# A change to a kernel

A Trainium2 kernel in raw Bass. Each change is traced through the code before it is run; then its result is given, and at the end why.

## The inputs

From the reference program:

~~~python
D_MODEL = 2048
BATCH = 1
SEQ = 256
DEPTH = 1
DEC_BATCH = 8
DEC_SEQ = 8
PAST_LEN = 2048
PAGE_SIZE = 128
D_MIX = 2 * D_MODEL
D_SSM = D_MIX // 2
D_CONV = D_MIX - D_SSM
SSD_HEAD_DIM = 64
SSD_HEADS = D_SSM // SSD_HEAD_DIM
SSD_GROUPS = 4
SSD_REP = SSD_HEADS // SSD_GROUPS
SSD_STATE = 128
SSD_CONV_W = 4
SSD_CHUNK = 128
D_XBC = D_SSM + 2 * SSD_GROUPS * SSD_STATE
CONF_CONV_W = 31
D_FF = 4 * D_MODEL
Z_END = D_SSM
XBC_END = Z_END + D_XBC
DT_END = XBC_END + SSD_HEADS
N_IN = DT_END + 2 * D_CONV
EPS = 1e-6
kernel_name = "hymba_ssd_conformer_sandwich_decoder_step"
_drawn_inputs = setup_inputs
def setup_inputs(seed: int = 0) -> dict:
    key = jax.random.key(seed)
    ks = jax.random.split(key, 24)
    nrm = lambda k, s, sc: jax.random.normal(k, s, jnp.float32) * sc
    dt0 = jnp.exp(jax.random.uniform(ks[8], (DEPTH, SSD_HEADS), jnp.float32) * (math.log(0.1) - math.log(0.001)) + math.log(0.001))
    dt_bias = dt0 + jnp.log(-jnp.expm1(-dt0))
    a_log = jnp.log(jax.random.uniform(ks[9], (DEPTH, SSD_HEADS), jnp.float32, 1.0, 16.0))
    return {
        "x_prompt": nrm(ks[0], (BATCH, SEQ, D_MODEL), 1.0),
        "x_sample": nrm(ks[1], (DEC_BATCH, DEC_SEQ, D_MODEL), 1.0),
        "state_ssm": nrm(ks[2], (DEPTH, DEC_BATCH, SSD_HEADS, SSD_HEAD_DIM, SSD_STATE), 0.3),
        "state_ssd_conv": nrm(ks[3], (DEPTH, DEC_BATCH, SSD_CONV_W - 1, D_XBC), 1.0),
        "state_conformer_conv": nrm(ks[4], (DEPTH, DEC_BATCH, CONF_CONV_W - 1, D_CONV), 0.5),
        "w_in": nrm(ks[5], (DEPTH, D_MODEL, N_IN), D_MODEL ** -0.5),
        "ssd_conv_w": nrm(ks[6], (DEPTH, SSD_CONV_W, D_XBC), SSD_CONV_W ** -0.5),
        "ssd_conv_b": nrm(ks[7], (DEPTH, D_XBC), 0.02),
        "dt_bias": dt_bias,
        "a_log": a_log,
        "d_skip": 1.0 + nrm(ks[10], (DEPTH, SSD_HEADS), 0.1),
        "ssd_norm_w": 1.0 + nrm(ks[11], (DEPTH, D_SSM), 0.05),
        "conf_conv_w": nrm(ks[12], (DEPTH, CONF_CONV_W, D_CONV), CONF_CONV_W ** -0.5),
        "conf_conv_b": nrm(ks[13], (DEPTH, D_CONV), 0.02),
        "conf_norm_w": 1.0 + nrm(ks[14], (DEPTH, D_CONV), 0.05),
        "conf_norm_b": nrm(ks[15], (DEPTH, D_CONV), 0.02),
        "w_out": nrm(ks[16], (DEPTH, D_MIX, D_MODEL), D_MIX ** -0.5),
        "norm_pre_mix": 1.0 + nrm(ks[17], (DEPTH, D_MODEL), 0.05),
        "norm_post_mix": 1.0 + nrm(ks[18], (DEPTH, D_MODEL), 0.05),
        "norm_pre_mlp": 1.0 + nrm(ks[19], (DEPTH, D_MODEL), 0.05),
        "norm_post_mlp": 1.0 + nrm(ks[20], (DEPTH, D_MODEL), 0.05),
        "w_up": nrm(ks[21], (DEPTH, D_MODEL, D_FF), D_MODEL ** -0.5),
        "w_down": nrm(ks[22], (DEPTH, D_FF, D_MODEL), D_FF ** -0.5),
    }
def setup_inputs(seed=0):
    import zlib
    import numpy as np
    out = dict(_drawn_inputs(seed))
    spreads = {}
    factors = {'conf_conv_b': 3.335, 'conf_norm_b': 6.93}
    for name, (base, spread) in spreads.items():
        noise = np.random.default_rng([zlib.crc32(name.encode()), seed]).standard_normal(out[name].shape)
        drawn = base * np.exp(spread * noise) if base else spread * noise
        out[name] = __import__('jax').numpy.asarray(drawn.astype(out[name].dtype))
    for name, factor in factors.items():
        out[name] = (out[name] * factor).astype(out[name].dtype)
    return out
~~~

## The kernel

This version passes the check below. Parts that the changes do not touch are left out, as marked.

~~~python
from contextlib import ExitStack
import numpy as np
import concourse.bass as bass
from concourse import mybir
F32 = mybir.dt.float32
F32R = mybir.dt.float32r
BF16 = mybir.dt.bfloat16
ALU = mybir.AluOpType
ACT = mybir.ActivationFunctionType
ds = bass.ds
P = 128
D = 2048
NT = D // P
SEQ = 256
NB, DS = 8, 8
TOK = SEQ + NB * DS
HEADS, HD, GROUPS, STATE = 32, 64, 4, 128
D_XBC = D + 2 * GROUPS * STATE
NX = D_XBC // P
TAPS, XTAPS = 31, 4
# ... lines 21 to 26 left out
VLEN = PEXT + NB * SEXT
XPEXT = XHALO + SEQ
XSEXT = XHALO + DS
XLEN = XPEXT + NB * XSEXT
VNEW = HALO + NB * DS
XNEW = XHALO + NB * XHALO
R_CONV, R_CB, R_NW, R_NB, R_SSD, R_PREMIX, R_POSTMIX, R_PREMLP, R_POSTMLP, R_XW, R_XB, R_DSKIP = (
    1, 32, 33, 34, 35, 36, 37, 38, 39, 40, 44, 0)
NROW = 45
Q_DT, Q_GLU, Q_XBC, Q_Z, Q_WC, Q_WS, Q_MLP = 0, 1, 17, 29, 37, 45, 53
# ... lines 37 to 43 left out
        self.sem, self.at, self.made = sem, 0, 0
    def inc(self, ins):
        ins.then_inc(self.sem, 1)
        self.at = self.at + 1
# ... lines 48 to 50 left out
        self.top, self.per, self.first = self.at, per, first
        self.at = (i - first) * per + self.top
# ... lines 53 to 55 left out
        self.at = self.top + turns * self.per
def build(nc, x_prompt, x_sample, state_ssm, state_ssd_conv, state_conf, w_in, ssd_conv_w, ssd_conv_b,
# ... lines 58 to 60 left out
    with ExitStack() as ctx:
        def sem(name):
            return ctx.enter_context(nc.semaphore(name))
        slab = ctx.enter_context(nc.sbuf_tensor("slab", [P, 53200], F32, align_bytes=64))
        base = (int(nc.sbuf_base) - 53200 * 4)
        cursor = [0]
        def place(name, shape, dt=F32, at=None):
            size = int(np.prod(shape[1:])) * (2 if dt == BF16 else 4)
            size = -(-size // 32) * 8
            off = cursor[0] if at is None else at
            if at is None:
                cursor[0] += size
            assert off + size <= 53200, (name, off, size)
            return nc.alloc_sbuf_tensor_at(name, shape, dt, offset=base + 4 * off)
# ... lines 75 to 80 stand in the diff
        ar = cursor[0]
        cursor[0] += 22240
        vx = place("vx", [P, NT, VLEN], at=ar)
        xb = place("xb", [P, NX, TOK], at=ar + NT * VLEN)
        zg = place("zg", [P, NT, TOK], at=ar + NT * VLEN + NX * TOK)
# ... lines 86 to 95 left out
        btok = place("btok", [P, 3, P], at=sc + 640)
        bm = place("bm", [P, NB, P], at=sc + 1024)
        xd = place("xd", [P, 3, P], at=sc + 2048)
        xdd = place("xdd", [P, 3, P], at=sc + 2432)
# ... lines 100 to 108 left out
        par = place("par", [P, NT, NROW])
# ... lines 110 to 113 left out
        mean1 = place("mean1", [P, P])
# ... lines 115 to 121 left out
        sqp = place("sqp", [P, TOK], at=cursor[0])
        rb = place("rb", [P, TOK])
        dcol = place("dcol", [HEADS, 2])
        selt = place("selt", [P, 2, HD], BF16)
        sm = cursor[0]
        xs = place("xs", [P, NX, NB * XHALO])
        xe = place("xe", [P, 2, 2, XLEN])
        vst = place("vst", [P, 2, VNEW])
# ... lines 130 to 140 stand in the diff
        dsk = place("dsk", [1, HEADS], at=sm)
        hw = place("hw", [HEADS, 8, TOK], at=ar + 18432)
        hst = place("hst", [96, TOK], at=ar + 18432 + 8 * TOK)
        hb = place("hb", [HEADS, 3, TOK], BF16, at=ar + 18432 + 9 * TOK)
        wgt = place("wgt", [P, 2, TOK], at=sm)
        h0 = place("h0", [P, 2, NB, P], at=sm + 640)
        hout = place("hout", [P, NB, P], at=sm + 2688)
        ecb = place("ecb", [P, 192], at=sm + 3712)
        hts = place("hts", [P, P], at=sm + 3904)
        ysum = place("ysum", [P, TOK], at=sm + 4032)
        gss = place("gss", [P, GROUPS, TOK], at=sm + 4352)
        sq2 = place("sq2", [P, 2, TOK], at=sm)
        acc2 = place("acc2", [P, 2, TOK], at=sm + 640)
        rh = place("rh", [P, 2, TOK], at=sm + 1280)
        hs = place("hs", [P, 2, TOK], at=sm + 1920)
        t4 = place("t4", [P, 4, TOK], at=sm + 2560)
        rb2 = place("rb2", [P, TOK], at=sm + 3840)
        q1 = place("q1", [P, TOK], at=sm + 4160)
# ... lines 159 to 161 left out
        ps = ctx.enter_context(nc.psum_tensor("ps", [P, 8, 512], F32))
        raw_ready = [sem(f"raw_ready{s}") for s in range(4)]
        hi_done, weights_used = sem("hi_done"), sem("weights_used")
        lo_done = [sem(f"lo_done{s}") for s in range(4)]
        ahi_done, act_ready = sem("ahi_done"), sem("act_ready")
        read_act, read_dve = sem("read_act"), sem("read_dve")
# ... lines 168 to 180 left out
        dt_act, dt_dve, dt_trans, dt_ready = sem("dt_act"), sem("dt_dve"), sem("dt_trans"), sem("dt_ready")
        vst_ready, vt_done, vtok_ready, vout = (
            sem("vst_ready"), sem("vt_done"), sem("vtok_ready"), sem("vout"))
        conv_turn, conv_begun, msum_done = sem("conv_turn"), sem("conv_begun"), sem("msum_done")
# ... lines 185 to 192 stand in the diff
        xst_ready, xtile_trans, xd_ready, seg_done, exp_done, mixw_done = (
            sem("xst_ready"), sem("xtile_trans"), sem("xd_ready"), sem("seg_done"), sem("exp_done"),
            sem("mixw_done"))
        h0_in = [sem("h0_in0"), sem("h0_in1")]
        h0_trans, h0t_ready, pstart_done, hts_ready = (
            sem("h0_trans"), sem("h0t_ready"), sem("pstart_done"), sem("hts_ready"))
# ... lines 199 to 216 left out
        def v_prompt(t, n, lo, hi):
            return vx[:, ds(t, n), lo:hi]
        def v_sample(t, n, lo, hi):
            return vx[:, ds(t, n), PEXT:VLEN].rearrange("p n (b j) -> p n b j", b=NB)[:, :, :, lo:hi]
        def v_sample1(t, lo, hi):
            return vx[:, t, PEXT:VLEN].rearrange("p (b j) -> p b j", b=NB)[:, :, lo:hi]
        def seqs(ap):
            return ap.rearrange("p (b j) -> p b j", b=NB)
# ... lines 225 to 232 left out
        def _(sp):
            for c in range(2):
                sp.dma_start(xn[:, c, :], x_prompt[0, c * P:(c + 1) * P, :]).then_inc(x_in[c], 16)
            sp.dma_start(xn[0:NB * DS, 2, :], x_sample.rearrange("b s d -> (b s) d")).then_inc(x_in[2], 16)
# ... lines 237 to 276 left out
        def _(pool):
# ... lines 278 to 311 left out
            pool.affine_select(out=blk[:], in_=blk[:], compare_op=ALU.is_ge, fill=0.0, base=64 + DS - 1,
                               pattern=[[DS, NB]], channel_multiplier=-1).then_inc(consts, 1)
# ... lines 314 to 319 left out
            pool.dma_start(s_cc[0, :, 0:HALO - DS, :], state_conf[0, :, DS:HALO, :]).then_inc(old_rows, 16)
# ... lines 321 to 324 left out
            pool.memset(vx[:, :, 0:HALO], 0.0).then_inc(halo_zero, 1)
# ... lines 326 to 336 left out
            def store_v(i):
                pool.wait_ge(vtok_ready, i + 1)
                pool.dma_start(p_cc[0, 0, :, ds(256 * i, 256)], vtok[0:HALO, :]).then_inc(vout, 16)
                pool.dma_start(s_cc[0, :, HALO - DS:HALO, ds(256 * i, 256)], vtok[HALO:VNEW, :]
                               ).then_inc(vout, 16)
            def sum_tile(j):
                pool.wait_ge(conv_turn, j + 2)
# ... lines 344 to 348 left out
            def split(pair0, i, c):
                pair, kq = pair0 + 2 * i + (c + 2) // 4, (c + 2) % 4
                pool.wait_ge(hi_done, 4 * pair + kq + 1)
                pool.tensor_tensor(wlo[:, kq, :, :], raw[:, kq, :, :], whi[:, kq, :, :].bitcast(F32),
                                   ALU.subtract).then_inc(lo_done[kq], 1)
# ... lines 354 to 369 left out
            def gather_x(i, p):
                pool.wait_ge(read_act, 8 + 2 * i + p + 1)
# ... lines 372 to 379 left out
            def store_x(i):
                pool.wait_ge(xtok_ready, i + 1)
                pool.dma_start(p_sc[0, 0, :, ds(512 * i, 512)], xtok[0:XHALO, :]).then_inc(xout, 16)
                pool.dma_start(s_sc[0].rearrange("b j d -> (b j) d")[:, ds(512 * i, 512)], xtok[XHALO:XNEW, :]
                               ).then_inc(xout, 16)
# ... lines 385 to 403 left out
            def z(i):
                for c in range(1, 6):
                    split(Q_Z, i, c)
                if isinstance(i, int) and i == 0:
                    store_x(5)
                split(Q_Z, i, 6)
                split(Q_Z, i, 7)
                sum_tile(13 + i)
            z(0)
            with pool.Fori(1, 3) as i:
                st.enter(i, 1, 1)
                z(i)
# ... lines 416 to 422 stand in the diff
                plain()
                g = zg[:, 4 * i + j, :]
                if j == 0:
                    st.inc(pool.tensor_tensor(gss[:, i, :], g, g, ALU.mult))
# ... lines 427 to 430 left out
                st.inc(pool.tensor_tensor(gss[:, i, :], gss[:, i, :], sqp[:], ALU.add))
                pool.wait_ge(pool_step, st.at)
                plain()
            pool.wait_ge(act_ready, 2 * NT)
            with pool.Fori(0, 4) as i:
                st.enter(i, 0, 7)
                for j in range(4):
                    pool.tensor_copy(selt[:], sel[:, ds(8 * i + 2 * j, 2)].unsqueeze(2).to_broadcast([P, 2, HD])
# ... lines 439 to 445 left out
            pool.wait_ge(bt_ready, GROUPS + 1)
# ... lines 447 to 475 left out
            pool.wait_ge(vout, 2 * 16 * 8)
            pool.wait_ge(xout, 2 * 16 * 6)
        @block.scalar
        def _(act):
            def root(out, mean_square):
                act.activation(out, mean_square, ACT.Sqrt, bias=eps[:, 0:1]).then_inc(rooted, 1)
            def expect_root():
                act.activation(eps[0:1, 1:2], eps[0:1, 0:1], ACT.Sqrt)
            def split(pair, kq, width=256):
                act.wait_ge(raw_ready[kq], 16 * (pair + 1))
                if not (isinstance(pair, int) and pair == 0):
                    act.wait_ge(weights_used, 4 * pair + kq - 3)
                act.activation(whi[:, kq, :, 0:width], raw[:, kq, :, 0:width], ACT.Copy).then_inc(hi_done, 1)
            def ahead(pair0, i, c):
                split(pair0 + 2 * i + (c + 2) // 4, (c + 2) % 4)
# ... lines 491 to 501 left out
            for c in range(3):
# ... lines 503 to 507 left out
                act.activation(junk, xn[0:n, c, :], ACT.Square, accum_out=ss[0:n, c:c + 1]).then_inc(ss_done, 1)
            act.wait_ge(ss_done, 3)
            act.activation(ss[:, 0:3], ss[:, 0:3], ACT.Sqrt, bias=eps[:, 0:1], scale=1.0 / D).then_inc(rooted, 1)
# ... lines 511 to 516 left out
            act.activation(sw[:, 0:NT, :], par[:, :, R_XW:R_XB + 1], ACT.Copy).then_inc(par_done, 1)
            act.wait_ge(rb_mm, 1)
            act.activation(rb[:], ps[:, 4, 0:TOK], ACT.Copy).then_inc(rb_done, 1)
# ... lines 520 to 522 left out
            def keep_x(t):
                act.wait_ge(x_trans, t + 1)
                act.activation(xt0[:, t, :], ps[:, t % 4, 0:TOK], ACT.Copy).then_inc(x_copied, 1)
            keep_x(0)
            for t in range(NT):
# ... lines 528 to 530 left out
                act.activation(ahi[:, t, :], t1[:, t % 2, :], ACT.Copy, scale=par[:, t, R_PREMIX:R_PREMIX + 1]
                               ).then_inc(ahi_done, 1)
# ... lines 533 to 566 left out
            def sigmoid(i):
                act.wait_ge(weights_used, 4 * (Q_GLU + 2 * i) + 4)
                if not (isinstance(i, int) and i == 0):
                    act.wait_ge(read_dve, i)
                act.activation(sg[:], gemm_bank(0), ACT.Sigmoid).then_inc(read_act, 1)
            def v_rows(i):
                act.wait_ge(vt_done, i + 1)
                if not (isinstance(i, int) and i == 0):
                    act.wait_ge(vout, 32 * i)
                act.activation(vtok[:], ps[0:VNEW, 5, 0:256], ACT.Copy).then_inc(vtok_ready, 1)
            def conv_begin(j):
                act.wait_ge(conv_turn, j + 1)
# ... lines 579 to 581 left out
                act.activation(seqs(vacc()[:, SEQ:TOK]), v_sample1(j, k, k + DS), ACT.Identity, scale=w,
                               bias=b).then_inc(conv_begun, 1)
# ... lines 584 to 601 left out
            def xbc_evac(i, p):
                r = 2 * i + p
                act.wait_ge(weights_used, 4 * (Q_XBC + r) + 4)
# ... lines 605 to 607 left out
                buf = xe[:, p, :, XPEXT:XLEN].rearrange("p n (b j) -> p n b j", b=NB)
# ... lines 609 to 611 left out
                act.activation(buf[:, :, :, XHALO:XSEXT],
                               ps[:, 2 * p:2 * p + 2, SEQ:TOK].rearrange("p n (b j) -> p n b j", b=NB),
                               ACT.Copy).then_inc(read_act, 1)
                act.wait_ge(read_act, 8 + 2 * i + p + 1)
                for n in range(2):
                    t = 4 * i + 2 * p + n
                    last = act.activation(xacc(n)[:, 0:XLEN - XHALO], xe[:, p, n, XHALO:XLEN], ACT.Identity,
                                          scale=sw[:, t, XTAPS - 1:XTAPS], bias=sw[:, t, XTAPS:XTAPS + 1])
                last.then_inc(xacc_begun, 1)
            def xbc_silu(i, p):
# ... lines 622 to 627 left out
                last.then_inc(xb_done, 1)
            def x_rows(i):
                act.wait_ge(xwt_done, i + 1)
                if not (isinstance(i, int) and i == 0):
                    act.wait_ge(xout, 32 * i)
                act.activation(xtok[:], ps[0:XNEW, 5, :], ACT.Copy).then_inc(xtok_ready, 1)
# ... lines 634 to 655 left out
            def z_silu(i, p):
                act.wait_ge(weights_used, 4 * (Q_Z + 2 * i + p) + 4)
                act.activation(zg[:, ds(4 * i + 2 * p, 2), :], gemm_bank(p), ACT.Silu).then_inc(read_act, 1)
            def z(i):
                for c in range(8):
                    ahead(Q_Z, i, c)
# ... lines 662 to 666 left out
                        x_rows(5)
                    if c == 3:
                        z_silu(i, 0)
                    if c == 7:
# ... lines 671 to 707 stand in the diff
                act.activation(xst[:], xb[:, T, :], ACT.Copy).then_inc(xst_ready, 1)
            def stage_b(i):
                if not (isinstance(i, int) and i == 0):
                    act.wait_ge(cb_done, i)
                act.activation(bt[:], xb[:, NT + i, :], ACT.Copy).then_inc(bt_ready, 1)
            def load_h0(T, slot):
                act.dma_start(h0[:, slot], state_ssm[0].rearrange("b (t e) p n -> (e p) t b n", e=2)[:, T]
                              ).then_inc(h0_in[slot], 16)
# ... lines 716 to 722 left out
            def decay(T, e):
                act.wait_ge(seg_done, 2 * T + e + 1)
                for c in range(3):
                    lo, hi = c * P, min((c + 1) * P, TOK)
                    last = act.activation(wgt[:, e, lo:hi], ps[:, 3, lo:hi], ACT.Relu, scale=-1.0,
                                          bias=tcol[:, c, ds(2 * T + e, 1)])
                last.then_inc(span_done, 1)
                act.wait_ge(span_done, 2 * T + e + 1)
                act.activation(wgt[:, e, :], wgt[:, e, :], ACT.Exp, scale=-1.0).then_inc(exp_done, 1)
            def wc(i, final=False):
                for j in range(4):
# ... lines 734 to 749 left out
                    if not (final and j == 3):
                        load_h0(T + 1, (j + 1) % 2)
                    ahead(Q_WC, i, 2 * j + 1)
# ... lines 753 to 755 left out
                    act.activation(ecb[:], ps[:, 2, TOK:512], ACT.Copy).then_inc(ecb_ready, 1)
                    decay(T, 1)
                    act.wait_ge(pstart_done, T + 1)
                    act.activation(hts[:], ps[:, 4, 384:512], ACT.Copy).then_inc(hts_ready, 1)
                    if j % 2:
                        p = j // 2
                        act.wait_ge(weights_used, 4 * (Q_WC + 2 * i + p) + 4)
                        act.activation(mix[:, ds(4 * i + 2 * p, 2), :], gemm_bank(0), ACT.Copy
                                       ).then_inc(read_act, 1)
                    if j == 3:
# ... lines 766 to 781 stand in the diff
            wc(3, final=True)
            expect_root()
            act.wait_ge(gn_mm, 1)
            act.activation(gss[:], ps[:, 2:6, 0:TOK], ACT.Sqrt, bias=eps[:, 0:1], scale=float(GROUPS)
                           ).then_inc(rooted, 1)
            for t in range(NT):
                act.wait_ge(gn_done, t // 4 + 1)
                act.wait_ge(weights_used, 4 * Q_WS)
                act.activation(ahi[:, t, :], zg[:, t, :], ACT.Copy, scale=par[:, t, R_SSD:R_SSD + 1]
                               ).then_inc(ahi_done, 1)
            with act.Fori(0, 4) as i:
                for c in range(8):
                    ahead(Q_WS, i, c)
            expect_root()
            ahead(Q_MLP, 0, 0)
            for n in range(2):
                act.wait_ge(mix_last, n + 1)
                act.activation(sqm[:, n, :], mix[:, NT - 2 + n, :], ACT.Square).then_inc(sqm_done, 1)
# ... lines 800 to 805 left out
            for g in range(4):
                for n in range(4):
                    t = 4 * g + n
                    act.wait_ge(xp_done, t + 1)
                    act.activation(ahi[:, t, :], mix[:, t, :], ACT.Copy, scale=par[:, t, R_PREMLP:R_PREMLP + 1]
                                   ).then_inc(ahi_done, 1)
# ... lines 812 to 820 left out
            def hidden(q, i, p):
                n = 8 * q + 2 * i + p
                act.wait_ge(rh_done, n + 1)
                act.activation(hs[:], rh[:], ACT.Square).then_inc(hs_done, 1)
                act.wait_ge(hs_done, n + 1)
                act.activation(hhi[:, ds(4 * i + 2 * p, 2), :], hs[:], ACT.Copy).then_inc(hhi_done, 1)
# ... lines 827 to 831 left out
            def down(q, i, last=False):
                for c in range(8):
                    if not (last and c >= 6):
                        ahead(q_down(q), i, c)
                    if c % 4 == 3 and isinstance(q, int) and q == 0:
                        p = c // 4
                        act.wait_ge(weights_used, 4 * (q_down(q) + 2 * i + p) + 4)
                        act.activation(ya[:, ds(4 * i + 2 * p, 2), :], gemm_bank(p), ACT.Copy
                                       ).then_inc(read_act, 1)
# ... lines 841 to 881 left out
        def _(dve):
            st = Steps(dve_step)
            def split(pair, kq, width=256):
                dve.wait_ge(hi_done, 4 * pair + kq + 1)
                dve.tensor_tensor(wlo[:, kq, :, 0:width], raw[:, kq, :, 0:width],
                                  whi[:, kq, :, 0:width].bitcast(F32), ALU.subtract).then_inc(lo_done[kq], 1)
            def ahead(pair0, i, c, shared=False):
                if shared and c:
                    return
                split(pair0 + 2 * i + (c + 2) // 4, (c + 2) % 4)
            dve.sem_inc(conv_turn, 1)
            dve.wait_ge(dsk_in, 16)
            dve.tensor_copy(prow[R_DSKIP:R_DSKIP + 1, :].rearrange("a (h p) -> a h p", p=HD),
                            dsk[:].unsqueeze(2).to_broadcast([1, HEADS, HD])).then_inc(dsk_done, 1)
            dve.wait_ge(rooted, 1)
            dve.wait_ge(consts, 3)
            dve.wait_ge(dve_step, st.inc(dve.reciprocal(ss[:, 0:3], ss[:, 0:3])))
# ... lines 899 to 925 left out
            X, E, A, S2, CUM, DL, DTE, ECUM = range(8)
            def row(r):
                return hw[:, r, :]
            def dt_part(c):
# ... lines 930 to 950 left out
                if c == 3:
# ... lines 952 to 963 left out
                    dve.tensor_tensor(seqs(hw[:, DL, SEQ:TOK]),
                                      seqs(hw[:, E, SEQ:TOK])[:, :, DS - 1:DS].to_broadcast([HEADS, NB, DS]),
                                      seqs(hw[:, E, SEQ:TOK]), ALU.subtract).then_inc(dt_dve, 1)
                if c == 4:
# ... lines 968 to 972 left out
                    dve.tensor_copy(hst[64:96, :], row(DTE)).then_inc(dt_dve, 1)
# ... lines 974 to 985 left out
            def make_v(i):
                dve.wait_ge(weights_used, 4 * (Q_GLU + 2 * i + 1) + 4)
                dve.wait_ge(read_act, i + 1)
# ... lines 989 to 996 left out
            def conv(j, c):
# ... lines 998 to 1002 left out
                for k in range(CUTS[c] - 1, CUTS[c + 1] - 1, -1):
                    src = (vx[:, j, k:k + SEQ], v_sample1(j, k, k + DS))
                    for s in range(2):
# ... lines 1006 to 1010 left out
                        if k == 0 and s == 1:
                            ins.then_inc(conv_turn, 1)
# ... lines 1013 to 1062 left out
            def z(i):
                for c in range(8):
                    ahead(Q_Z, i, c, shared=True)
                    if c == 0 and isinstance(i, int) and i == 0:
                        xconv(5, 1)
                    conv(13 + i, c)
            z(0)
            with dve.Fori(1, 3) as i:
# ... lines 1071 to 1117 stand in the diff
                    T = 4 * i + j
                    first = isinstance(i, int) and i == 0 and j == 0
                    ahead(Q_WC, i, 2 * j)
                    if j == 0:
# ... lines 1122 to 1124 left out
                        dve.tensor_tensor(bm[:], btok[:, 2, :].unsqueeze(1).to_broadcast([P, NB, P]),
                                          blk[:].unsqueeze(2).to_broadcast([P, NB, P]), ALU.mult
                                          ).then_inc(bm_ready, 1)
# ... lines 1128 to 1130 left out
                    dve.tensor_tensor(xd[:].rearrange("p c (h d) -> p c h d", h=2), xt3,
                                      tcol[:, :, ds(HEADS + 2 * T, 2)].unsqueeze(3).to_broadcast([P, 3, 2, HD]),
                                      ALU.mult)
                    dve.tensor_tensor(xdd[:].rearrange("p c (h d) -> p c h d", h=2), xt3,
                                      tcol[:, :, ds(2 * HEADS + 2 * T, 2)].unsqueeze(3).to_broadcast([P, 3, 2, HD]),
# ... lines 1136 to 1159 left out
                    dve.tensor_tensor(pst[:], ps[:, 4, P:2 * P], s0s[:], ALU.add).then_inc(pst_done, 1)
# ... lines 1161 to 1166 left out
                    dve.tensor_tensor(ysum[:, P:TOK], ysum[:, P:TOK], yoff[:], ALU.add).then_inc(y_read, 1)
# ... lines 1168 to 1171 left out
            dve.wait_ge(act_ready, 2 * NT)
            dve.wait_ge(dt_ready, 1)
            dve.wait_ge(read_act, 28)
# ... lines 1175 to 1180 left out
            for g in range(GROUPS):
                dve.reciprocal(gss[:, g, :], gss[:, g, :]).then_inc(gn_root, 1)
# ... lines 1183 to 1186 left out
            for t in range(NT):
                dve.wait_ge(ahi_done, 2 * NT + t + 1)
                dve.scalar_tensor_tensor(out=alo[:, t, :], in0=zg[:, t, :], scalar=par[:, t, R_SSD:R_SSD + 1],
                                         in1=ahi[:, t, :].bitcast(F32), op0=ALU.mult, op1=ALU.subtract
                                         ).then_inc(act_ready, 1)
            def ws(i, last=False):
                for c in range(8):
                    ahead(Q_WS, i, c)
                    if c % 4 == 3:
                        p = c // 4
                        dve.wait_ge(weights_used, 4 * (Q_WS + 2 * i + p) + 4)
# ... lines 1198 to 1203 left out
                        else:
                            m = mix[:, ds(4 * i + 2 * p, 2), :]
                            dve.tensor_tensor(m, gemm_bank(p), m, ALU.add).then_inc(read_dve, 1)
# ... lines 1207 to 1215 left out
            def x1_lo(t):
                dve.wait_ge(ahi_done, 3 * NT + t + 1)
                dve.scalar_tensor_tensor(out=alo[:, t, :], in0=mix[:, t, :],
                                         scalar=par[:, t, R_PREMLP:R_PREMLP + 1],
                                         in1=ahi[:, t, :].bitcast(F32), op0=ALU.mult, op1=ALU.subtract
                                         ).then_inc(act_ready, 1)
            for g in range(4):
                if g:
                    dve.wait_ge(xp_done, 4 * g)
                if g:
                    dve.tensor_tensor(t4[:], xr[:, 4 * g:4 * g + 4, :],
                                      q1[:].unsqueeze(1).to_broadcast([P, 4, TOK]), ALU.mult).then_inc(t4_done, 1)
                for n in range(4):
# ... lines 1229 to 1232 left out
                    dve.scalar_tensor_tensor(out=mix[:, t, :], in0=mix[:, t, :],
                                             scalar=par[:, t, R_POSTMIX:R_POSTMIX + 1], in1=t4[:, n, :],
                                             op0=ALU.mult, op1=ALU.add).then_inc(xp_done, 1)
# ... lines 1236 to 1329 left out
        def _(pe):
# ... lines 1331 to 1388 left out
            for kq in range(4):
                pe.wait_ge(act_ready, 4 * kq + 4)
# ... lines 1391 to 1405 left out
            def glu(i):
                first = isinstance(i, int) and i == 0
                for p in range(2):
                    if first:
                        pe.wait_ge(x_copied, NT)
                    elif p == 0:
                        pe.wait_ge(read_act, i)
# ... lines 1413 to 1428 left out
            def turn_xw(i):
# ... lines 1430 to 1432 left out
                else:
                    pe.wait_ge(xtok_ready, i)
# ... lines 1435 to 1439 left out
            def xbc(i):
                first = isinstance(i, int) and i == 0
                for p in range(2):
                    if first:
                        pe.wait_ge(*((read_act, 8) if p == 0 else (read_dve, 8)))
                    else:
                        pe.wait_ge(read_act, 8 + 2 * i + p - 1)
                    for kq in range(4):
                        granule(Q_XBC + 2 * i + p, kq, 2 * p, ahi, alo)
# ... lines 1449 to 1453 left out
            def z(i, tail=False):
                for p in range(2):
                    pe.wait_ge(read_act, 20 + 2 * i + p - 1)
                    for kq in range(4):
                        granule(Q_Z + 2 * i + p, kq, 2 * p, ahi, alo)
                        if isinstance(i, int) and i == 0 and p == 1 and kq == 0:
                            turn_xw(5)
# ... lines 1461 to 1474 stand in the diff
            z(3, tail=True)
            def scan_front(i, j):
                T = 4 * i + j
                first = isinstance(i, int) and i == 0 and j == 0
                if j == 0:
                    pe.wait_ge(bt_ready, i + 1)
                    if not first:
                        pe.wait_ge(pst_done, T)
# ... lines 1483 to 1489 stand in the diff
                    last.then_inc(bt_trans, 1)
                    for c, off in enumerate((0, P, TOK - P)):
                        hi = min((c + 1) * P, TOK)
                        last = pe.matmul(ps[:, 2, c * P:hi], bt[:, off:off + P], xb[:, NT + GROUPS + i, c * P:hi],
# ... lines 1494 to 1522 left out
            def scan_back(i, j):
# ... lines 1524 to 1534 left out
                pe.matmul(ps[:, 4, 384:512], btok[:, 0, :], xdd[:, 0, :], start=True, stop=True
                          ).then_inc(pstart_done, 1)
                if not first:
                    pe.wait_ge(y_read, T)
                pe.wait_ge(h0t_ready, T + 1)
                for b in range(NB):
                    for e in range(2):
# ... lines 1542 to 1549 stand in the diff
                for h in range(2):
                    own_rows = slice(64 + 32 * h, 96 + 32 * h)
# ... lines 1552 to 1557 stand in the diff
                first = isinstance(i, int) and i == 0
                for j in range(4):
                    p, kq = j // 2, 2 * (j % 2)
# ... lines 1561 to 1567 stand in the diff
                        pe.wait_ge(act_ready, NT + 4 * kq + 8)
                    granule(Q_WC + 2 * i + p, kq + 1, 0, ahi, alo)
                    scan_back(i, j)
            for i in range(4):
                wc(i)
# ... lines 1573 to 1576 left out
            for g in range(GROUPS):
                last = pe.matmul(ps[:, 2 + g, 0:TOK], mean1[:], gss[:, g, :], start=True, stop=True)
# ... lines 1579 to 1602 left out
            def piece(s, slot, kq, bank, first=False):
                pe.wait_ge(lo_done[slot], s // 4 + 1)
                for n in range(2):
                    out = ps[:, bank + n, 0:TOK]
                    for k in range(4):
                        kk = 4 * kq + k
                        if first and n == 0:
                            pe.wait_ge(act_ready, 3 * NT + kk + 1)
# ... lines 1611 to 1614 left out
                last.then_inc(weights_used, 1)
            def up0(q, counts):
                gemm(q_up(q), 0, ahi, alo, counts)
            for s in range(8):
# ... lines 1619 to 1621 left out
                if p == 0:
                    pe.wait_ge(act_ready, 3 * NT + 4 * kq + 1)
# ... lines 1624 to 1682 left out
~~~

## The check

Each version is built for the chip and then run in the instruction-level simulator with its race detector on. The run must end, and the outputs must be finite and agree with the reference within bounds. A version can fail by a data race, a semaphore race, a deadlock, NaN or inf, wrong values, a read of memory that it has not written, or a refusal by the build. The simulator fills memory that was never written with NaN and refuses most reads of bytes that still belong to an earlier tile.

## Change 1, to the kernel above

~~~diff
--- before.py
+++ after.py
@@ -75,6 +75,7 @@
         a_off = 0
         ahi = place("ahi", [P, NT, TOK], F32R)
         alo = place("alo", [P, NT, TOK], F32R)
+        cf = place("cf", [P, NT, TOK], at=NT * TOK)
         raw = place("raw", [P, 4, 4, 256])
         whi = place("whi", [P, 4, 4, 256], F32R)
         wlo = place("wlo", [P, 4, 4, 256], F32R)
@@ -130,11 +131,11 @@
         vtok = place("vtok", [VNEW, 256])
         xw = place("xw", [P, 2, 2, XNEW])
         xtok = place("xtok", [XNEW, 512])
-        sqs = place("sqs", [P, TOK], at=cursor[0])
         sg = place("sg", [P, 2, TOK])
         msum = place("msum", [P, TOK])
         own = cursor[0]
-        sqb = place("sqb", [P, 4, TOK])
+        sqb = [place("sqb0", [P, 4, TOK]), place("sqb1", [P, 4, TOK], at=sm + 640),
+               place("sqb2", [P, 4, TOK], at=sm + 1920)]
         t1 = place("t1", [P, 2, TOK], at=own)
         ss = place("ss", [P, 4], at=own + 640)
         diag = place("diag", [P, 3, P], at=own + 648)
@@ -185,8 +186,8 @@
         xacc_begun = sem("xacc_begun")
         xconv_done, xb_done, xw_ready, xwt_done, xtok_ready, xout = (
             sem("xconv_done"), sem("xb_done"), sem("xw_ready"), sem("xwt_done"), sem("xtok_ready"), sem("xout"))
-        mean_mm, mean_done, cent_done, sq_ready, sq_summed, sq_used, var_root, cn_done, silu_done = (
-            sem("mean_mm"), sem("mean_done"), sem("cent_done"), sem("sq_ready"), sem("sq_summed"), sem("sq_used"),
+        mean_mm, cent_done, sq_ready, sq_added, sq_used, var_root, cn_done, silu_done = (
+            sem("mean_mm"), sem("cent_done"), sem("sq_ready"), sem("sq_added"), sem("sq_used"),
             sem("var_root"), sem("cn_done"), sem("silu_done"))
         bt_ready, bt_trans, btok_ready, bm_ready, cb_done = (
             sem("bt_ready"), sem("bt_trans"), sem("btok_ready"), sem("bm_ready"), sem("cb_done"))
@@ -416,7 +417,7 @@
                 st.leave(2)
             pool.wait_ge(pool_step, st.at)
             pool.sem_inc(msum_done, 1)
-            for c in (1, 3, 5, 7):
+            for c in (1, 2, 3, 5, 6, 7):
                 split(Q_Z, 3, c)
             def square_tile(i, j):
                 pool.wait_ge(g_done, 4 * i + j + 1)
@@ -671,37 +672,43 @@
                         z_silu(i, 1)
             def square_group(gg):
                 act.wait_ge(cent_done, gg + 1)
-                if gg:
-                    act.wait_ge(sq_summed, gg)
-                act.activation(sqb[:, :, 0:SEQ], v_prompt(4 * gg, 4, 0, SEQ), ACT.Square)
+                if gg == 3:
+                    act.wait_ge(sq_added, 1)
+                buf = sqb[gg if gg < 3 else 1]
+                act.activation(buf[:, :, 0:SEQ], v_prompt(4 * gg, 4, 0, SEQ), ACT.Square)
                 for n in range(4):
-                    last = act.activation(seqs(sqb[:, n, SEQ:TOK]), v_sample1(4 * gg + n, 0, DS), ACT.Square)
+                    last = act.activation(seqs(buf[:, n, SEQ:TOK]), v_sample1(4 * gg + n, 0, DS), ACT.Square)
                 last.then_inc(sq_ready, 1)
             z(0)
             with act.Fori(1, 3) as i:
                 z(i)
+            def conf_silu(gg):
+                act.wait_ge(cn_done, gg + 1)
+                for t in range(4 * gg, 4 * gg + 4):
+                    w, b = par[:, t, R_NW:R_NW + 1], par[:, t, R_NB:R_NB + 1]
+                    tile = cf[:, t, :]
+                    last = act.activation(tile, tile, ACT.Silu, bias=b, scale=w)
+                last.then_inc(silu_done, 1)
+            act.wait_ge(vout, 2 * 16 * 8)
+            act.wait_ge(xout, 2 * 16 * 6)
             for c in range(8):
                 ahead(Q_Z, 3, c)
-                if c == 0:
-                    act.wait_ge(mean_mm, 1)
-                    act.activation(rb[:], ps[:, 4, 0:TOK], ACT.Copy).then_inc(mean_done, 1)
+                if c == 2:
+                    square_group(0)
+                    square_group(1)
                 if c == 3:
+                    square_group(2)
+                    square_group(3)
+                    expect_root()
+                if c == 5:
+                    act.wait_ge(sq_used, 1)
+                    root(rb[:], ps[:, 5, 0:TOK])
+                if c == 6:
                     z_silu(3, 0)
-                if 2 <= c <= 5:
-                    square_group(c - 2)
-            expect_root()
-            act.wait_ge(sq_used, 4)
-            root(rb[:], ps[:, 4, 0:TOK])
-            def conf_silu(t):
-                w, b = par[:, t, R_NW:R_NW + 1], par[:, t, R_NB:R_NB + 1]
-                act.wait_ge(cn_done, t // 4 + 1)
-                act.activation(vx[:, t, 0:SEQ], vx[:, t, 0:SEQ], ACT.Silu, bias=b, scale=w)
-                act.activation(v_sample1(t, 0, DS), v_sample1(t, 0, DS), ACT.Silu, bias=b, scale=w
-                               ).then_inc(silu_done, 1)
-            for t in range(NT):
-                conf_silu(t)
-                if t == 3:
-                    z_silu(3, 1)
+                    conf_silu(0)
+            conf_silu(1)
+            conf_silu(2)
+            z_silu(3, 1)
             def stage_x(T):
                 if not (isinstance(T, int) and T == 0):
                     act.wait_ge(xtile_trans, T)
@@ -766,16 +773,14 @@
                         stage_b(i + 1)
                     stage_x(T + 1)
                     store_h(T)
-            act.wait_ge(act_ready, 2 * NT)
             act.wait_ge(dt_ready, 1)
             act.wait_ge(xb_done, 12)
+            act.wait_ge(msum_done, 1)
+            load_h0(0, 0)
+            act.wait_ge(cn_done, 4)
             stage_b(0)
             stage_x(0)
-            act.wait_ge(sq_used, 4)
-            act.wait_ge(msum_done, 1)
-            act.wait_ge(vout, 2 * 16 * 8)
-            act.wait_ge(xout, 2 * 16 * 6)
-            load_h0(0, 0)
+            conf_silu(3)
             wc(0)
             with act.Fori(1, 3) as i:
                 wc(i)
@@ -1071,47 +1076,51 @@
                 st.enter(i, 1, CONV_STEPS)
                 z(i)
                 st.leave(2)
-            def on_group(gg, op, sem_):
+            row = ps[:, 4, 0:TOK]
+            row_p = row[:, 0:SEQ].unsqueeze(1).to_broadcast([P, 4, SEQ])
+            row_s = seqs(row[:, SEQ:TOK]).unsqueeze(1).to_broadcast([P, 4, NB, DS])
+            def center(gg):
                 v = v_prompt(4 * gg, 4, 0, SEQ)
-                dve.tensor_tensor(v, v, rb[:, 0:SEQ].unsqueeze(1).to_broadcast([P, 4, SEQ]), op)
+                dve.tensor_tensor(v, v, row_p, ALU.subtract)
                 v = v_sample(4 * gg, 4, 0, DS)
-                dve.tensor_tensor(v, v, seqs(rb[:, SEQ:TOK]).unsqueeze(1).to_broadcast([P, 4, NB, DS]), op
-                                  ).then_inc(sem_, 1)
-            for c in range(8):
-                if c % 2 == 0:
-                    ahead(Q_Z, 3, c)
-                if c == 0:
-                    dve.wait_ge(mean_done, 1)
-                    dve.wait_ge(conv_turn, NT + 1)
-                    dve.wait_ge(msum_done, 1)
-                if c <= 3:
-                    on_group(c, ALU.subtract, cent_done)
-                if 3 <= c <= 6:
-                    dve.wait_ge(sq_ready, c - 2)
-                    if c > 3:
-                        dve.wait_ge(sq_used, c - 3)
-                    dve.tensor_reduce(sqs[:], sqb[:].rearrange("p n t -> p t n"), axis=mybir.AxisListType.X,
-                                      op=ALU.add).then_inc(sq_summed, 1)
+                dve.tensor_tensor(v, v, row_s, ALU.subtract).then_inc(cent_done, 1)
+            def normalize(gg):
+                dve.wait_ge(weights_used, 4 * (Q_WC - 1) + gg + 1)
+                out = cf[:, 4 * gg:4 * gg + 4, :]
+                dve.tensor_tensor(out[:, :, 0:SEQ], v_prompt(4 * gg, 4, 0, SEQ), row_p, ALU.mult)
+                dve.tensor_tensor(out[:, :, SEQ:TOK].rearrange("p n (b j) -> p n b j", b=NB),
+                                  v_sample(4 * gg, 4, 0, DS), row_s, ALU.mult).then_inc(cn_done, 1)
+            def conf_act(gg):
+                dve.wait_ge(silu_done, gg + 1)
+                t = 4 * gg
+                out = cf[:, t:t + 4, :]
+                dve.tensor_copy(ahi[:, t:t + 4, :], out).then_inc(ahi_done, 4)
+                dve.wait_ge(ahi_done, NT + 4 * gg + 4)
+                dve.tensor_tensor(alo[:, t:t + 4, :], out, ahi[:, t:t + 4, :].bitcast(F32), ALU.subtract
+                                  ).then_inc(act_ready, 4)
+            ahead(Q_Z, 3, 0)
+            dve.wait_ge(mean_mm, 1)
+            dve.wait_ge(conv_turn, NT + 1)
+            for gg in range(4):
+                center(gg)
+            for n in range(3):
+                dve.wait_ge(sq_ready, n + 2)
+                if n:
+                    dve.wait_ge(sq_added, n)
+                dve.tensor_tensor(sqb[0][:], sqb[0][:], sqb[n + 1 if n < 2 else 1][:], ALU.add
+                                  ).then_inc(sq_added, 1)
+            dve.wait_ge(sq_added, 3)
+            dve.tensor_tensor(sqb[0][:, 0:2, :], sqb[0][:, 0:2, :], sqb[0][:, 2:4, :], ALU.add).then_inc(sq_added, 1)
+            ahead(Q_Z, 3, 4)
             dve.wait_ge(rooted, 2)
-            dve.reciprocal(rb[:], rb[:]).then_inc(var_root, 1)
+            dve.reciprocal(row, rb[:]).then_inc(var_root, 1)
             dve.wait_ge(var_root, 1)
-            for gg in range(4):
-                on_group(gg, ALU.mult, cn_done)
-            for gg in range(4):
-                if gg == 0:
-                    dve.wait_ge(weights_used, 4 * Q_WC)
-                dve.wait_ge(silu_done, 4 * gg + 4)
-                t = 4 * gg
-                dve.tensor_copy(ahi[:, t:t + 4, 0:SEQ], v_prompt(t, 4, 0, SEQ))
-                dve.tensor_copy(ahi[:, t:t + 4, SEQ:TOK].rearrange("p n (b j) -> p n b j", b=NB),
-                                v_sample(t, 4, 0, DS)).then_inc(ahi_done, 4)
-                dve.wait_ge(ahi_done, NT + 4 * gg + 4)
-                dve.tensor_tensor(alo[:, t:t + 4, 0:SEQ], v_prompt(t, 4, 0, SEQ),
-                                  ahi[:, t:t + 4, 0:SEQ].bitcast(F32), ALU.subtract)
-                dve.tensor_tensor(alo[:, t:t + 4, SEQ:TOK].rearrange("p n (b j) -> p n b j", b=NB),
-                                  v_sample(t, 4, 0, DS),
-                                  ahi[:, t:t + 4, SEQ:TOK].bitcast(F32).rearrange("p n (b j) -> p n b j", b=NB),
-                                  ALU.subtract).then_inc(act_ready, 4)
+            for gg in range(3):
+                normalize(gg)
+            conf_act(0)
+            normalize(3)
+            for gg in range(1, 4):
+                conf_act(gg)
             xt3 = ps[:, 4, 0:384].rearrange("p (c h d) -> p c h d", c=3, h=2)
             def wc(i):
                 for j in range(4):
@@ -1461,14 +1470,16 @@
                         if tail and p == 0 and kq == 0:
                             pe.wait_ge(msum_done, 1)
                             pe.wait_ge(dt_ready, 1)
+                            pe.wait_ge(xtok_ready, 6)
+                            pe.wait_ge(xb_done, 12)
                             pe.matmul(ps[:, 4, 0:TOK], mean1[:], msum[:], start=True, stop=True
                                       ).then_inc(mean_mm, 1)
-                        if tail and p == 1:
-                            pe.wait_ge(sq_summed, kq + 1)
-                            if kq == 0:
-                                pe.wait_ge(mean_done, 1)
-                            pe.matmul(ps[:, 4, 0:TOK], mean1[:], sqs[:], start=(kq == 0), stop=(kq == 3)
-                                      ).then_inc(sq_used, 1)
+                        if tail and p == 1 and kq == 0:
+                            pe.wait_ge(sq_added, 4)
+                            for n in range(2):
+                                last = pe.matmul(ps[:, 5, 0:TOK], mean1[:], sqb[0][:, n, :], start=(n == 0),
+                                                 stop=(n == 1))
+                            last.then_inc(sq_used, 1)
             z(0)
             with pe.Fori(1, 3) as i:
                 z(i)
@@ -1483,7 +1494,7 @@
                         pe.wait_ge(hts_ready, T)
                         pe.wait_ge(mixw_done, 2 * T)
                     else:
-                        pe.wait_ge(var_root, 1)
+                        pe.wait_ge(cn_done, 4)
                         pe.wait_ge(read_act, 28)
                     for c, off in enumerate((0, P, TOK - P)):
                         last = pe.transpose(ps[:, 4, c * P:(c + 1) * P], bt[:, off:off + P], ident[:])
@@ -1542,8 +1553,6 @@
                         pe.matmul(ps[e * HD:(e + 1) * HD, 5, 448 + DS * b:456 + DS * b],
                                   h0t[:, b, e * HD:(e + 1) * HD],
                                   xb[:, NT + GROUPS + i, SEQ + DS * b:SEQ + DS * (b + 1)], start=True, stop=True)
-                pe.wait_ge(hts_ready, T + 1)
-                pe.matmul(ps[:, 5, TOK:448], hts[:], xb[:, NT + GROUPS + i, P:SEQ], start=True, stop=True)
                 for c in range(2):
                     pe.matmul(ps[:, 4, c * P:(c + 1) * P], xdd[:, c, :], btok[:, c, :], start=True, stop=True)
                 pe.wait_ge(bm_ready, i + 1)
@@ -1552,6 +1561,8 @@
                     last = pe.matmul(ps[:, 6 + h, :], xdd[own_rows, 2, :], bm[own_rows, 4 * h:4 * h + 4, :],
                                      start=True, stop=True)
                 last.then_inc(st_done, 1)
+                pe.wait_ge(hts_ready, T + 1)
+                pe.matmul(ps[:, 5, TOK:448], hts[:], xb[:, NT + GROUPS + i, P:SEQ], start=True, stop=True)
                 pe.wait_ge(mixw_done, 2 * T + 2)
                 within().then_inc(y_done, 1)
             def wc(i):
@@ -1561,7 +1572,7 @@
                     if first and j < 2:
                         pe.wait_ge(act_ready, NT + 4 * kq + 4)
                     if kq == 0:
-                        pe.wait_ge(read_act, 28 + 2 * i + p)
+                        pe.wait_ge(read_act, 28 + 2 * i + p if not first or p else 27)
                     granule(Q_WC + 2 * i + p, kq, 0, ahi, alo)
                     scan_front(i, j)
                     if first and j < 2:
~~~

### Trace

1. Hunks in order.
- `cf`: new F32 name over words 5120..10239.
- `sqs` goes; `sqb` becomes three buffers, `own`, `sm+640`, `sm+1920`.
- `mean_done` and `sq_summed` go; `sq_added` comes.
- Pool: splits c=2 and 6 are added for Q_Z, 3.
- ACT: the squares, root, silus and `z_silu(3, 1)` are rearranged; the vout/xout waits move up.
- ACT prologue to `wc`: `load_h0`, a `cn_done` wait, the stages, then `conf_silu(3)`.
- DVE: the mean row is read from bank 4; adds replace the reduces; `normalize` writes `cf`; `conf_act` is new.
- PE: mean in bank 4, variance in bank 5; `scan_front` waits `cn_done` 4; the hts matmul moves after `st_done`; the first wc wait becomes `read_act` 27.

2. Where does `cf` lie? `ahi` starts at cursor 0 and takes 16·320 = 5120 words, so `at=NT * TOK` is exactly `alo`. PE still reads `alo` during pair 36. `normalize(gg)` waits `weights_used` 4·36+gg+1 = 145..148, the end of the granule kq=gg that reads tiles 4gg..4gg+3. Writing `cf` is therefore safe for every group. `conf_act` writes `ahi` after `silu_done`, which needs `cn_done` and so the same granule. Its `alo` write has the same pattern as its input `out`, so the in-place update is element for element.

3. Do the square buffers hit live data? Offsets from `sm`: xs 0..576, xe 576..1968, vst to 2160, vtok to 2416, xw to 2528, xtok to 3040, sg to 3680, msum to 4000, sqb0 4000..5280. sqb1 is 640..1920, inside xe. sqb2 is 1920..3200, over the end of xe, vst, vtok, xw, xtok and part of sg, but not msum. ACT waits `vout` 256 and `xout` 192 first. `cent_done` follows `mean_mm`, behind `xtok_ready` 6 and `xb_done` 12. The earlier readers are behind it. The cursor does not grow, since `sqb0` takes the place of `sqb` at the same size and `sqb1`, `sqb2` and `cf` are placed with `at=`.

4. Adds by hand. n=0: `sq_ready` 2, sqb0+=sqb1, `sq_added` 1. n=1: `sq_ready` 3, index 2, self wait 1. n=2: `sq_ready` 4, index 1, self wait 2. `square_group(3)` refills sqb1 only after `sq_added` 1. The fold waits 3 and reaches 4. PE then sums two tiles in bank 5, start on n=0 and stop on n=1: all 16 squared tiles are counted once.

5. Can the tail stall? ACT c=0..2 need `weights_used` 139, 140, 141. PE gives 141 before it waits for the mean inputs. Those come from Pool before its splits, and from earlier phases. Squares 0 and 1 need `cent_done` 1 and 2, and DVE, after its c=0 split, needs only `mean_mm` and `conv_turn`. ACT c=3 needs 142, c=4 143, c=5 144. PE reaches them with lo halves from Pool (kq 0, 1, 3) and from DVE's c=0 (kq 2). Pair 36 kq0 uses Pool's c=2, then PE waits `sq_added` 4; all squares were issued at c=2 and 3. `sq_used` 1 then frees the root. DVE's c=4 split needs `hi_done` 147, issued by ACT before its wait on `sq_used`. No cycle appears here.

6. Onward: `normalize(0..2)` need 145..147, whose lo halves exist. `conf_act(0)` needs `silu_done` 1 from ACT c=6. `normalize(3)` needs 148 from Pool's c=5. ACT waits `cn_done` 4 only after silus 0 to 2, and `conf_silu(3)` precedes `wc(0)`, so DVE finishes `conf_act(3)`. PE's first `scan_front` waits `bt_ready` 1, `cn_done` 4 and `read_act` 28, all independent of it.

7. Split counts: lo_done[0] takes pairs 36 and 37 from Pool, then pair 38 from DVE. DVE's increment needs `hi_done` for 38, which needs `weights_used` of 37 kq0, which PE gives after its wait on that semaphore. The change of engine is ordered. lo_done[2] has both of its tail increments on DVE.

8. Operands on bank 4: `center` and `normalize` each take one PSUM and one SBUF input, and `reciprocal(row, rb[:])` writes a 4-byte dtype. The Trainium skill's PSUM page allows both. The read after the reciprocal is behind `var_root`. `normalize` reads centred vx: `sq_ready` 4 implies `cent_done` 4, so the same-engine read after write has a wait. PE overwrites bank 4 only after `cn_done` 4; bank 5's reader, the root, also lies behind that.

9. Python name: `row` was a function in the DVE body and is rebound to an access pattern. Its printed calls are in `dt_part`, whose result `dt_ready` precedes the tail. No printed call follows the rebinding.

10. `load_h0(0, 0)` writes 640..1664, over sqb1. ACT comes from `conf_silu(2)`, so `cn_done` 3, which lies after DVE's self wait on `sq_added` 3. That covers both reads of sqb1. Is bt's move earlier safe? The definition of `sc` is left out. If it lies on vx, `cn_done` 4 means vx has been fully read; other placements cannot be judged.

11. `read_act`: 8 + 12 + 8 = 28. The 27th is `z_silu(3, 0)`, reading banks 0 and 1, exactly the banks that the first wc granule writes. Banks 2 and 3 wait for 28 in `scan_front`. For p=1 the wait stays 29.

12. The hts move. Formerly `hts_ready` T+1 stood before `pe.matmul(ps[:, 4, c * P:(c + 1) * P], xdd...)`. Now those matmuls write bank 4 columns 0..255 while ACT may still copy `ps[:, 4, 384:512]` into `hts`. DVE's `pst` read of bank 4, columns 128..255, can overlap that copy too. Bytes are disjoint and data is right either way. But the PSUM page says that two engines on one bank and quadrant at once collide, whatever the columns. Does anything else order them? `y_read` T is from the previous turn. `h0t_ready` T+1 has its producer left out, and `bm_ready` stands after these matmuls. The sixteen b/e matmuls give distance in time, not order. No printed line closes it at bank level; at byte level it is harmless.

13. hts data itself: the hts matmul waits `hts_ready` T+1, and ACT's next write needs `pstart_done` T+2, issued later by PE. Its start flag clears bits in bank 5 before `within()`, as in the old order, so accumulation is unchanged.

14. Weighing: aliases, counts, reuse and progress close. The one exposed place is bank 4 in `scan_back`, possible rather than certain, and dependent on whether the check compares banks or bytes. The riskiest new access otherwise is `cf` over `alo`, closed by `dve.wait_ge(weights_used, 4 * (Q_WC - 1) + gg + 1)`. A pass is the likelier forecast, with a bank conflict as the main alternative.

Verdict before the run: it passes the check (chance of passing: 68 in 100).

### Result

The version failed with a data race.

~~~text
PsumBankConflict: PSUM bank conflict (core 0): Activation READ(ps) and the earlier PE WRITE(ps) both use PSUM bank 4, partitions 0-31, and nothing orders them: the earlier instruction is PE instruction #3768 and engine Activation is only synchronized with PE instructions through #3750.
Prior Instruction I-9960 :  PE Matmult out=[dt.float32@ps_set+2176:[[4096, 128], [1, 128]]] in=[dt.float32@btok_67_set+128:[[384, 128], [1, 128]], dt.float32@xdd_70_set+128:[[384, 128], [1, 128]]] start_tensor_calc=True stop_tensor_calc=True tile_size=(128, 128) tile_position=(0, 0) 
Current Instruction I-2269 : ACT Activation wait:S[pstart_done]>=1 out=[dt.float32@hts_119_set:[[128, 128], [1, 128]]] in=[dt.float32@ps_set+2432:[[4096, 128], [1, 128]], 0, 1, 0] func=ActivationFunctionType.Copy  update:S[hts_ready]++1
~~~

## Why change 1 failed

Another version passed the same check. Against the failing version:

~~~diff
--- before.py
+++ after.py
@@ -1553,16 +1553,16 @@
                         pe.matmul(ps[e * HD:(e + 1) * HD, 5, 448 + DS * b:456 + DS * b],
                                   h0t[:, b, e * HD:(e + 1) * HD],
                                   xb[:, NT + GROUPS + i, SEQ + DS * b:SEQ + DS * (b + 1)], start=True, stop=True)
-                for c in range(2):
-                    pe.matmul(ps[:, 4, c * P:(c + 1) * P], xdd[:, c, :], btok[:, c, :], start=True, stop=True)
                 pe.wait_ge(bm_ready, i + 1)
                 for h in range(2):
                     own_rows = slice(64 + 32 * h, 96 + 32 * h)
-                    last = pe.matmul(ps[:, 6 + h, :], xdd[own_rows, 2, :], bm[own_rows, 4 * h:4 * h + 4, :],
-                                     start=True, stop=True)
-                last.then_inc(st_done, 1)
+                    pe.matmul(ps[:, 6 + h, :], xdd[own_rows, 2, :], bm[own_rows, 4 * h:4 * h + 4, :],
+                              start=True, stop=True)
                 pe.wait_ge(hts_ready, T + 1)
                 pe.matmul(ps[:, 5, TOK:448], hts[:], xb[:, NT + GROUPS + i, P:SEQ], start=True, stop=True)
+                for c in range(2):
+                    last = pe.matmul(ps[:, 4, c * P:(c + 1) * P], xdd[:, c, :], btok[:, c, :], start=True, stop=True)
+                last.then_inc(st_done, 1)
                 pe.wait_ge(mixw_done, 2 * T + 2)
                 within().then_inc(y_done, 1)
             def wc(i):
~~~

In `scan_back`, the matmul into `ps[:, 4, 384:512]` increments `pstart_done`. That lets ACT run `act.activation(hts[:], ps[:, 4, 384:512], ACT.Copy)`, which reads bank 4.

Before the change, `pe.wait_ge(hts_ready, T + 1)` stood ahead of `pe.matmul(ps[:, 4, c * P:(c + 1) * P], xdd[:, c, :], ...)`, so the bank-4 writes followed the copy. The change moved this wait below them.

The message names the pair at T = 0. PE I-9960 writes at offset 2176 = 4·512 + 128, the c = 1 matmul. ACT I-2269 reads at 2432 = 4·512 + 384 and waits only for `pstart_done` 1. The columns are disjoint, but the bank and partitions 0-31 are shared. ACT is synchronized with PE through #3750, and the write is #3768.

The repair puts both bank-4 matmuls after `pe.wait_ge(hts_ready, T + 1)`. Since `hts_ready` fires when the copy completes, this is a real cure.

The deciding rule is in the message and on the Trainium skill's PSUM page: two engines in one bank and quadrant collide whatever the columns. By that page, an overlap on the chip raises `PSUM_COLLISION`, and the colliding reader mostly gets wrong data, so `hts` could be corrupted (not run).

The trace in hindsight. Step 12 found the place and the missing order, but also said: "Bytes are disjoint and data is right either way." The PSUM page it cited says colliding reads mostly return wrong data, so that sentence is false.

Step 14 rated the spot as "dependent on whether the check compares banks or bytes". The check's text names only a data race and does not settle that, but the rule that step 12 had itself cited goes by bank and quadrant, so the bank level was the one to judge by. It also called the place possible rather than certain, though it rightly placed it in `scan_back`. The race detector looks for an order, and step 12 had just shown that none was printed.

Step 12's second suspicion, DVE's `pst` read of bank 4 overlapping the ACT copy, was never reported. The passing version moves `last.then_inc(st_done, 1)` after the `hts_ready` wait, which likely orders that pair too, if `pst` waits on `st_done`.

The counts in steps 2, 3, 5 and 7 hold on recount.

To carry over. When a change moves a cross-engine wait below PSUM matmuls, list every access between the old and new place and compare them with the awaited reader by bank and quadrant, because disjoint columns do not make the pair safe.
